# A change to a kernel

A Trainium2 kernel in raw Bass. Each change is traced through the code before it is run; then its result is given, and at the end why.

## The inputs

From the reference program:

~~~python
D_MODEL = 2048
BATCH = 1
SEQ = 512
DEPTH = 1
DEC_BATCH = 8
DEC_SEQ = 4
PAST_LEN = 4096
PAGE_SIZE = 128
D_MIX = D_MODEL
D_GLA = D_MIX // 2
GLA_HEADS = 4
GLA_DK = D_GLA // 2 // GLA_HEADS
GLA_DV = D_GLA // GLA_HEADS
GLA_RANK = 16
GLA_TAU = 16.0
GLA_CHUNK = 64
D_CONV = D_MIX // 4
CONV_W = 3
D_CM = D_MIX // 4
CM_HEADS = 4
CM_HD = D_CM // CM_HEADS
CM_CHUNK = 128
D_FF = ((8 * D_MODEL + 3 * 256 - 1) // (3 * 256)) * 256
EPS = 1e-6
IN_SIZES = (GLA_HEADS * GLA_DK, GLA_HEADS * GLA_DK, D_GLA, D_GLA, GLA_RANK,
            D_CONV, D_CONV, D_CONV, D_CM, D_CM)
D_IN = sum(IN_SIZES)
kernel_name = "hybrid_gla_shortconv_chunkmlp_step"
_drawn_inputs = setup_inputs
def setup_inputs(seed: int = 0) -> dict:
    key = jax.random.key(seed)
    ks = jax.random.split(key, 24)
    nrm = lambda k, s: jax.random.normal(k, s, dtype=jnp.float32)
    return {
        "x_prompt": nrm(ks[0], (BATCH, SEQ, D_MODEL)),
        "x_sample": nrm(ks[1], (DEC_BATCH, DEC_SEQ, D_MODEL)),
        "state_gla": nrm(ks[2], (DEPTH, DEC_BATCH, GLA_HEADS, GLA_DK, GLA_DV)),
        "state_conv": nrm(ks[3], (DEPTH, DEC_BATCH, CONV_W - 1, D_CONV)),
        "norm1_g": 1.0 + 0.05 * nrm(ks[4], (DEPTH, D_MODEL)),
        "w_in": nrm(ks[5], (DEPTH, D_MODEL, D_IN)) * D_MODEL ** -0.5,
        "w_a2": nrm(ks[6], (DEPTH, GLA_RANK, GLA_HEADS * GLA_DK)) * GLA_RANK ** -0.5,
        "b_a": 0.1 * nrm(ks[7], (DEPTH, GLA_HEADS * GLA_DK)),
        "gla_g": 1.0 + 0.05 * nrm(ks[8], (DEPTH, D_GLA)),
        "conv_w": nrm(ks[9], (DEPTH, CONV_W, D_CONV)) * CONV_W ** -0.5,
        "conv_b": 0.01 * nrm(ks[10], (DEPTH, D_CONV)),
        "cm_ln_g": 1.0 + 0.05 * nrm(ks[11], (DEPTH, D_CM)),
        "cm_ln_b": 0.01 * nrm(ks[12], (DEPTH, D_CM)),
        "cm_ws": 0.1 * nrm(ks[13], (DEPTH, CM_HEADS, CM_CHUNK, CM_CHUNK)),
        "cm_bs": 1.0 + 0.1 * nrm(ks[14], (DEPTH, CM_HEADS, CM_CHUNK)),
        "w_out": nrm(ks[15], (DEPTH, D_MIX, D_MODEL)) * D_MIX ** -0.5,
        "norm2_g": 1.0 + 0.05 * nrm(ks[16], (DEPTH, D_MODEL)),
        "w_gate": nrm(ks[17], (DEPTH, D_MODEL, D_FF)) * D_MODEL ** -0.5,
        "w_up": nrm(ks[18], (DEPTH, D_MODEL, D_FF)) * D_MODEL ** -0.5,
        "w_down": nrm(ks[19], (DEPTH, D_FF, D_MODEL)) * D_FF ** -0.5,
        "final_g": 1.0 + 0.05 * nrm(ks[20], (D_MODEL,)),
    }
def setup_inputs(seed=0):
    import zlib
    import numpy as np
    out = dict(_drawn_inputs(seed))
    spreads = {}
    factors = {'gla_g': 3.239, 'conv_b': 8.0, 'cm_ln_b': 5.759, 'cm_bs': 3.194, 'norm2_g': 2.826}
    for name, (base, spread) in spreads.items():
        noise = np.random.default_rng([zlib.crc32(name.encode()), seed]).standard_normal(out[name].shape)
        drawn = base * np.exp(spread * noise) if base else spread * noise
        out[name] = __import__('jax').numpy.asarray(drawn.astype(out[name].dtype))
    for name, factor in factors.items():
        out[name] = (out[name] * factor).astype(out[name].dtype)
    return out
~~~

## The kernel

This version passes the check below. Parts that the changes do not touch are left out, as marked.

~~~python
import math
from contextlib import ExitStack
import concourse.bass as bass
from concourse import mybir
F32 = mybir.dt.float32
F32R = mybir.dt.float32r
I32 = mybir.dt.int32
ALU = mybir.AluOpType
ACT = mybir.ActivationFunctionType
P = 128
D = 2048
KT = D // P
TP = 512
DB, DS = 8, 4
TS = DB * DS
T = TP + TS
QB = P + DS
TH = T // 2
HEADS, DK, DV, RANK = 4, 128, 256, 16
CHUNK = 64
KZ = 6 * RANK + 2
NCHUNK = TP // CHUNK
PAIRS = NCHUNK // 2
DFF = 5632
FT = DFF // P
EPS = 1e-6
T_Q, T_CV, T_CONV, T_CU, T_R, N_IN = 1, 17, 21, 33, 37, 39
HK = KT // 2
CH = HK * P
RING = 4
SHIFT = 4
BACKWARD = (2, 5)
RAW = 2
NP = 7
NR = 3
NQ = NR + 6
HQ = 6
Q_ORDER = (0, 1, 2, 3, 4, None, 5, 6)
NPQ = len(Q_ORDER)
C_Q = 10
C_T = C_Q + NPQ * NQ
C_OUT = C_T + 2 * (N_IN - T_CV)
MIX_SINGLE_AT = C_OUT - 6
HP = HK // 2
PAIRS_H = (3, 3, 4, 4, 4, 4)
PAIR_AT = tuple(sum(PAIRS_H[:c]) for c in range(len(PAIRS_H)))
NCH = len(PAIRS_H)
BATCHES = KT // 4
C_B = C_OUT + NP * BATCHES
C_ST = C_B + KT
NS = FT + NCH * BATCHES
HID_FORM = (0, 3, 6, 1, 4, 2, 5)
TAIL = NS - BATCHES
C11, C22, C12, C21 = range(4)
PARTS = ((0, 1), (1, 1), (0, 0), (1, 0))
HELD = TAIL - 1
HELD_ORDER = (0, 1, 2, 5, 4)
LAST_ORDER = HELD_ORDER + (3, 3, 6, 6)
T_OF = (0, 3, 1, 2)
T_LAST = HK - 1
MIX_ORDER = list(range(4, 12)) + list(range(12, KT)) + list(range(4))
HEAD_ORDER = (2, 3, 1, 0)
# ... lines 63 to 73 stand in the diff
ON_AT = tuple(C_T + i for i in (31, 32.5, 34, 35.5))
R_AT = C_T + 36
Z_BANK = (0, 1, 2, 3, 3)
WARM = 14
NV_OUT = 10
SPLIT_AT = {1: 2, 7: 3, 11: 4, 15: 5}
V_G1, V_G2, V_GF, V_GLA, V_CW, V_CB, V_LG, V_LB, NV = 0, 16, 32, 48, 56, 68, 72, 76, 80
A_KINDS = ("var1", "vt", "z", "b", "mu", "var_cm", "vvt", "p", "s", "on")
V_KINDS = A_KINDS + ("kdt", "zc", "qs")
def has_part(kinds, piece):
    return piece[0] in kinds and (kinds is V_KINDS or piece[0] != "s" or piece[1] == 1)
def mixer_plan():
    plan = {}
    for kind, places in (("var1", (VAR1_AT,)), ("z", Z_AT), ("b", B_AT), ("kdt", (KDT_AT,)), ("qs", QS_AT),
                         ("mu", (MU_AT,)), ("var_cm", (VAR_CM_AT,)), ("vvt", (VVT_AT,)), ("zc", ZC_AT), ("vt", VT_AT),
                         ("p", P_AT), ("s", S_AT), ("on", ON_AT)):
        for i, c in enumerate(places):
            plan.setdefault(c, []).append((kind, i))
    order = [piece for c in sorted(plan) for piece in plan[c]]
    return plan, order
def tile_of(c):
    return c // 2 if c < C_Q else T_CV + (c - C_T) // 2
class Count:
    def __init__(self):
        self.n = 0
    def up(self):
        self.n += 1
        return self.n
def build(nc, xT, w_alr, w_in, w_kv, w_kc, w_oa, w_out, w_gu, w_d4, w_d3, vecs, wa2, wm, wsbd, bs, s0, cbuf, ident, tri, maskA, maskS,
          bmask, yT, gla_p, gla_s, conv_o, cmv):
    with ExitStack() as ctx:
        def sb(name, shape, dt=F32):
            return ctx.enter_context(nc.sbuf_tensor(name, shape, dt))
        def sem(name):
            return ctx.enter_context(nc.semaphore(name))
        vec = sb("vec", [P, NV])
        idn = sb("idn", [P, P])
        onesf = sb("onesf", [P, P])
        rstd = sb("rstd", [P, T])
        tmp = sb("tmp", [P, 2, T])
        one = sb("one", [1, 1])
        cst = sb("cst", [P, 4, 2 + 2 * DB])
        w_raw = sb("w_raw", [P, RAW, CH])
        w_hi = sb("w_hi", [P, RING, CH + SHIFT], F32R)[:, :, 0:CH]
        w_lo = sb("w_lo", [P, RING, CH + SHIFT], F32R)[:, :, 0:CH]
        with nc.sbuf_tensor("y_first", [P, 4, HK, TH], F32) as y_first:
            pass
        op_hi = sb("op_hi", [P, KT, T], F32R)
        op_lo = sb("op_lo", [P, KT, T], F32R)
        with ExitStack() as late:
            late.enter_context(nc.sbuf_tensor("trunk_head", [P, 9, T], F32))
            hf_hi = late.enter_context(nc.sbuf_tensor("hf_hi", [P, NP, TH], F32R))
            hf_lo = late.enter_context(nc.sbuf_tensor("hf_lo", [P, NP, TH], F32R))
        trunk = sb("trunk", [P, KT, T])
        with nc.sbuf_tensor("y_second", [P, 4, HK, TH], F32) as y_second:
            pass
        with ExitStack() as late:
            sg_hi = late.enter_context(nc.sbuf_tensor("sg_hi", [P, 3, HK, TH], F32R))
            sg_lo = late.enter_context(nc.sbuf_tensor("sg_lo", [P, 3, HK, TH], F32R))
            hst = late.enter_context(nc.sbuf_tensor("hst", [P, 4, T], F32))
            w_22 = late.enter_context(nc.sbuf_tensor("w_22", [P, CH], F32))
            w_12 = late.enter_context(nc.sbuf_tensor("w_12", [P, CH], F32))
            w_s = late.enter_context(nc.sbuf_tensor("w_s", [P, CH], F32))
        with ExitStack() as late:
            th = late.enter_context(nc.sbuf_tensor("th", [P, 4, HQ, TH], F32R))
            tl = late.enter_context(nc.sbuf_tensor("tl", [P, 4, HQ, TH], F32R))
            alr_b = late.enter_context(nc.sbuf_tensor("alr_b", [P, T], F32))
            kv_22 = late.enter_context(nc.sbuf_tensor("kv_22", [P, HQ * P], F32))
            kv_12 = late.enter_context(nc.sbuf_tensor("kv_12", [P, HQ * P], F32))
            kv_s = late.enter_context(nc.sbuf_tensor("kv_s", [P, HQ * P], F32))
            kv_c = late.enter_context(nc.sbuf_tensor("kv_c", [P, CH], F32))
        with ExitStack() as states:
            s0_hi = states.enter_context(nc.sbuf_tensor("s0_hi", [P, 2, 4 * DV], F32R))
            s0_lo = states.enter_context(nc.sbuf_tensor("s0_lo", [P, 2, 4 * DV], F32R))
        with ExitStack() as late:
            late.enter_context(nc.sbuf_tensor("mix_head", [P, KT, T], F32))
            fa_hi = late.enter_context(nc.sbuf_tensor("fa_hi", [P, 3, HP, TH], F32R))
            fa_lo = late.enter_context(nc.sbuf_tensor("fa_lo", [P, 3, HP, TH], F32R))
        mix = sb("mix", [P, KT, T])
        kd = sb("kd", [P, 4, HEADS * DK])
# ... lines 154 to 254 left out
        post_v = sem("post_v")
# ... lines 256 to 350 left out
        def parts(kinds, piece):
            return sum(has_part(kinds, p) for p in order[:number(piece)])
# ... lines 353 to 411 left out
        def _(sp):
# ... lines 413 to 451 left out
            def store_s0(i):
                sp.wait_ge(post_v, parts(V_KINDS, ("s", i + 2)))
                sp.dma_start(s0_dram(gla_s, i), S0[:, i % 2, :]).then_inc(s0_out[i % 2], 16)
            def load_s0(i, again=0):
# ... lines 456 to 459 left out
                else:
                    sp.wait_ge(chunk_done, C_T)
# ... lines 462 to 496 left out
            for c in range(C_T, C_OUT):
                if c == C_T + 6:
                    sp.wait_ge(chunk_done, C_T)
                    sp.dma_start(wa2s, wa2).then_inc(wa_in, 16)
                if c == C_T + 14:
# ... lines 502 to 504 left out
                if c == C_T + 15:
# ... lines 506 to 513 left out
                if c == P_AT[-1] + 10:
                    sp.wait_ge(post_v, parts(V_KINDS, ("p", PAIRS - 1)))
# ... lines 516 to 526 left out
                if c == C_T:
                    sp.wait_ge(lo_ready, split_q(NPQ * (NQ - 1) + 4))
                    sp.dma_start(w_raw[:, 0, :], w_in[2 * 4]).then_inc(w_landed[0], 16)
                elif c == C_T + 1:
                    sp.wait_ge(s_kv_made, 4 * NQ - 1)
                    sp.dma_start(w_raw[:, 1, :], w_in[2 * 4 + 1]).then_inc(w_landed[1], 16)
                else:
                    load(c, w_in[c - C_T + 2 * 4], c)
# ... lines 535 to 673 left out
            nc.gpsimd.affine_select(out=wsb[:], in_=wsb[:], compare_op=ALU.is_ge, fill=0.0, base=0,
                                    pattern=[[0, 4], [1, TS]], channel_multiplier=-1).then_inc(zeroed, 1)
            for i, a in enumerate((1, 0)):
                pool.wait_ge(factor, i + 1)
                pool.wait_ge(y_scaled, KT + 4 * i)
                for k in range(NV_OUT, KT, 2):
                    y = trunk[:, k:k + 2, a * TH:(a + 1) * TH]
                    nc.gpsimd.tensor_tensor(y_out[a][k // HP][:, k % HP:k % HP + 2, :], y, rstd[:, a * TH:(a + 1) * TH].unsqueeze(1).to_broadcast([P, 2, TH]),
                                            ALU.mult).then_inc(out_p, 1)
        @block.scalar
        def _(act):
            own, took = Count(), Count()
            def chain(ins):
                ins.then_inc(a_own, 1)
                act.wait_ge(a_own, own.up())
            def load_tables(function):
                chain(nc.scalar.activation(one[:], one[:], function))
            def load_log():
                nc.scalar.preload_act_table_set("natural_log_exp_and_others")
            def take():
                act.wait_ge(v_to_a, took.up())
            def split_hi(c, slot):
                act.wait_ge(w_landed[slot % RAW], landed(c, slot))
                if not isinstance(c, int) or c >= 6:
                    act.wait_ge(chunk_done, c - 3)
                nc.scalar.copy(w_hi[:, slot % RING, :], w_raw[:, slot % RAW, :]).then_inc(hi_ready, 1)
            act.dma_start(vec[:], vecs).then_inc(consts_in, 16)
            act.dma_start(w_raw[:, 0, 0:CH // 2], w_in[0][:, 0:CH // 2]).then_inc(first_in, 16)
            act.wait_ge(zeroed, 1)
            load_tables(ACT.Sqrt)
            act.wait_ge(consts_in, 16)
            for k in range(KT):
                if k in (0, 2):
                    act.wait_ge(x_single[k // 2], 16)
                else:
                    act.wait_ge(x_in[k // 2], 16)
                nc.scalar.mul(op_hi[:, k, :], trunk[:, k, :], vec[:, V_G1 + k:V_G1 + k + 1]).then_inc(op_h, 1)
                if k == 0:
                    act.wait_ge(first_in, 16)
                    nc.scalar.copy(w_hi[:, 2, 0:CH // 2], w_raw[:, 0, 0:CH // 2]).then_inc(first_hi, 1)
                elif k == 1:
                    act.wait_ge(alr_w_in, 16)
                    act.wait_ge(zeroed, 3)
                    nc.scalar.copy(alw[:, :, 0:RANK], al_raw.rearrange("p (k m) -> p k m", k=KT)).then_inc(alr_hi, 1)
                    act.wait_ge(w_landed[0], landed(2, 2))
                    nc.scalar.copy(w_hi[:, 2, CH // 2:], w_raw[:, 0, CH // 2:]).then_inc(hi_ready, 1)
                elif k in SPLIT_AT:
                    split_hi(SPLIT_AT[k], SPLIT_AT[k])
            def early(out, src):
                nc.scalar.copy(two(out), src).then_inc(acc_free, 1)
            def t_hi_kv(i):
                at, end = GROUPS[i]
                act.wait_ge(kvt_made, 3 * (i + 1))
                nc.scalar.copy(th[:, :, at:end, :], xg[:, at:end, :, :].rearrange("p i b t -> p b i t")).then_inc(kvt_h, 1)
            act.wait_ge(alr_w, 1)
            for k in range(KT):
                if k >= 2:
                    act.wait_ge(sq_add, k - 1)
                nc.scalar.activation(tmp[:, k % 2, :], trunk[:, k, :], ACT.Square).then_inc(sq_done, 1)
                if k < 2 * HQ:
                    act.wait_ge(op_rdy, k + 1)
                    nc.scalar.mul(trunk[:, k, :], trunk[:, k, :], vec[:, V_G1 + k:V_G1 + k + 1]).then_inc(x_scaled, 1)
                if k == HK:
                    split_hi(6, 6)
                    act.wait_ge(chunk_done, 4)
                    early(alr, g23[0:2 * RANK, :, 0:TH])
                    early(q_first, accv(1))
                if k in (9, 12):
                    split_hi(4 + k // 3, 4 + k // 3)
                if k == 13:
                    act.wait_ge(chunk_done, 6)
                    act.wait_ge(kvt_rdy, 1)
                    early(qT[:, 1, :], accv(2))
                if k in (7, 11):
                    t_hi_kv(k // 4 - 1)
            def split_s0_hi(i):
                act.wait_ge(s0_in[i % 2], 16 * (i // 2 + 1))
                if i >= 2:
                    act.wait_ge(inter, number(("qs", i - 2)))
                if i == 0:
# ... lines 754 to 759 stand in the diff
                for e in range(2):
                    nc.scalar.activation(osq[:, e, :], mix[:, 2 * HEAD_ORDER[h] + e, :], ACT.Square).then_inc(osq_a, 1)
            def post(kind, i):
                if kind in ("z", "var_cm", "on"):
                    load_log()
                act.wait_ge(inter, number((kind, i)))
                last = None
                if kind == "var1":
                    last = nc.scalar.activation(two(rstd[:]), g01[:, :, 0:TH], ACT.Sqrt, bias=EPS, scale=1.0 / D)
                elif kind == "vt":
                    if i:
                        last = nc.scalar.copy(v[:, 4 * i - 2:4 * i, :, :], g23[:].rearrange("p a (j e) -> p a j e", j=4))
                elif kind == "z":
                    js = range(4) if i == 0 else (4,)
                    rows = P if i == 0 else TS
                    for j in js:
                        last = nc.scalar.activation(loga[0:rows, j, :], g[Z_BANK[j]][0:rows, :], ACT.Abs)
                    chain(last)
                    for j in js:
                        last = nc.scalar.activation(loga[0:rows, j, :], loga[0:rows, j, :], ACT.Exp, scale=-1.0)
                    chain(last)
                    for j in js:
                        last = nc.scalar.activation(loga[0:rows, j, :], loga[0:rows, j, :], ACT.Ln, bias=1.0)
                        if j < 3:
                            last.then_inc(a_to_v, 1)
                elif kind == "b":
                    w = 4 * (P if i < 4 else TS)
                    nc.scalar.activation(ex_p[:, 0:w], g[0][:, 0:w], ACT.Exp).then_inc(a_to_v, 1)
                    nc.scalar.activation(ex_n[:, 0:w], g[0][:, 0:w], ACT.Exp, scale=-1.0).then_inc(a_to_v, 1)
                    take()
                    last = nc.scalar.activation(ex_g[:, 0:w], ex_g[:, 0:w], ACT.Exp)
                elif kind == "mu":
                    for h in range(4):
                        take()
                        if h >= 2:
                            act.wait_ge(cm_add, h - 1)
                        last = nc.scalar.activation(cmq[:, h % 2, :], mix[:, 12 + h, :], ACT.Square)
                        if h < 3:
                            last.then_inc(cm_sq, 1)
                elif kind == "var_cm":
                    chain(nc.scalar.activation(two(lnb[:]), g23[:, :, 0:TH], ACT.Ln, bias=EPS, scale=1.0 / (4 * P)))
                    last = nc.scalar.activation(lnb[:], lnb[:], ACT.Exp, scale=-0.5)
                elif kind == "vvt":
                    act.wait_ge(post_v, parts(V_KINDS, ("var_cm", 0)))
                    act.dma_start(cmv, mix[:, 12:16, TP:T]).then_inc(cmv_out, 16)
                    nc.scalar.copy(vvt[:, 2, :], g[2])
                    last = nc.scalar.copy(vvt[:, 3, :], g[3])
                elif kind == "p":
                    last = nc.scalar.copy(mix[:, 0:8, P * i:P * (i + 1)],
                                          g01[:].rearrange("p a (s t) -> p (a s) t", s=4))
                elif kind == "s":
                    if i == 1:
                        nc.scalar.copy(vs4[0:TS, :], vs)
                        nc.scalar.copy(vs4[2 * TS:3 * TS, :], vs).then_inc(a_to_v, 1)
                        last = nc.scalar.copy(mix[:, 0:8, TP:T], g[0][:, 0:8 * TS].rearrange("p (s t) -> p s t", s=8))
                elif kind == "on":
                    chain(nc.scalar.activation(two(orstd), g01[:, :, 0:TH], ACT.Ln, bias=EPS, scale=1.0 / DV))
                    last = nc.scalar.activation(orstd, orstd, ACT.Exp, scale=-0.5)
                if last is None:
                    last = act.nop()
                last.then_inc(post_a, 1)
                if kind == "on" and i < 3:
                    out_squares(i + 1)
            def evac(t):
                if T_CV <= t < T_CONV:
                    take()
                    m = mix[:, 12 + t - T_CV, :]
                    nc.scalar.activation(m, m, ACT.Gelu).then_inc(gelu_done, 1)
                elif t >= T_CU:
                    gate_tile(t - T_CU, ACT.Gelu if t < T_R else ACT.Silu)
            def op_hi_tile(k):
                if k < KT - 2:
                    act.wait_ge(mix_done, k - 3)
                act.wait_ge(chunk_done, C_OUT)
                nc.scalar.copy(op_hi[:, k, :], mix[:, MIX_ORDER[k], :]).then_inc(op_h, 1)
            def mix_single_hi():
                act.wait_ge(mix_done, 4)
                act.wait_ge(front_done, 2 * NR)
                act.wait_ge(post_v, parts(V_KINDS, order[-1]))
                act.wait_ge(inter, number(order[-1]))
# ... lines 840 to 923 left out
            for i in range(4):
# ... lines 925 to 927 left out
                split_hi(C_T + i, C_T + i)
            for c in range(C_T, C_OUT):
# ... lines 930 to 947 left out
                if c == OSQ_AT:
                    act.wait_ge(post_v, parts(V_KINDS, ("p", PAIRS - 1)))
                    act.wait_ge(post_a, parts(A_KINDS, ("p", PAIRS - 1)))
                    out_squares(0)
                split_hi(c + 4, c + 4)
                if c == R_AT:
                    act.wait_ge(r_in, 16)
                    for i in range(2 * NR):
                        nc.scalar.activation(trunk[:, KT - 2 * NR + i, :], trunk[:, KT - 2 * NR + i, :], ACT.Silu)\
# ... lines 957 to 1028 left out
            def silu_gate(q):
                act.wait_ge(gate_in, q + 1)
                nc.scalar.activation(gate, gate, ACT.Silu).then_inc(gate_act, 1)
# ... lines 1032 to 1080 left out
            load_tables(ACT.Sqrt)
# ... lines 1082 to 1129 left out
            for s in range(1, NS - 1):
                for idx in range(NP if s != HELD else len(HELD_ORDER)):
# ... lines 1132 to 1138 left out
                    if s <= FT:
                        if idx == 0 and s >= 3 and s % 2:
                            hidden_t_hi(s - 2)
                        if s == 1 and idx == 1:
                            std()
                            load_tables(ACT.Silu)
# ... lines 1145 to 1194 left out
        def _(pe):
# ... lines 1196 to 1259 left out
            def piece(kind, i):
# ... lines 1261 to 1270 left out
                elif kind == "var_cm":
                    before = order[:number(("mu", 0))]
                elif (kind, i) == ("s", 0):
                    before = order[:number(("var_cm", 0))]
                if (kind, i) == ("zc", 0):
                    pe.wait_ge(post_v, parts(V_KINDS, ("vvt", 0)))
                elif any(p[0] in V_KINDS for p in before):
                    pe.wait_ge(post_v, sum(p[0] in V_KINDS for p in before))
# ... lines 1279 to 1301 left out
                elif kind == "mu":
                    pe.wait_ge(cm_sum, 3)
                    last = ones_product(g23, lnb[:])
                elif kind == "var_cm":
# ... lines 1306 to 1432 left out
            for c in range(C_T, C_OUT):
# ... lines 1434 to 1607 left out
        def _(dve):
# ... lines 1609 to 1722 left out
            def post(kind, i):
                dve.wait_ge(inter, number((kind, i)))
                last = None
                if kind == "var1":
                    dve.wait_ge(post_a, parts(A_KINDS, (kind, i)))
# ... lines 1728 to 1730 left out
                elif kind == "z":
                    for j in (range(4) if i == 0 else (4,)):
# ... lines 1733 to 1735 left out
                        else:
                            dve.wait_ge(post_a, parts(A_KINDS, (kind, i)))
# ... lines 1738 to 1740 left out
                elif kind == "b":
# ... lines 1742 to 1761 left out
                    dve.wait_ge(post_a, parts(A_KINDS, (kind, i)))
# ... lines 1763 to 1770 left out
                        nc.vector.tensor_tensor(heads(ex_g), kT[:, :, tok], heads(ex_g), ALU.mult)
                    last = nc.vector.tensor_tensor(kT[:, :, tok], kT[:, :, tok], heads(ex_n), ALU.mult)
                elif kind == "kdt":
                    chain(kd_out(4))
                    last = nc.vector.tensor_tensor(egp[:, ::2, :], egp[:, ::2, :], egp[:, 1::2, :], ALU.mult)
                elif kind == "mu":
                    for h in range(4):
                        nc.vector.scalar_tensor_tensor(out=two(mix[:, 12 + h, :]), in0=g23[:, :, 0:TH],
                                                       scalar=-1.0 / (4 * P), in1=two(mix[:, 12 + h, :]),
                                                       op0=ALU.mult, op1=ALU.add).then_inc(v_to_a, 1)
                    for h in range(4):
                        if h < 3:
                            dve.wait_ge(cm_sq, h + 1)
                        else:
                            dve.wait_ge(post_a, parts(A_KINDS, (kind, i)))
                        if h == 0:
                            last = nc.vector.tensor_copy(lnb[:], cmq[:, 0, :])
                        else:
                            dve.wait_ge(cm_add, h)
                            last = nc.vector.tensor_tensor(lnb[:], lnb[:], cmq[:, h % 2, :], ALU.add)
                        if h < 3:
                            last.then_inc(cm_add, 1)
                elif kind == "var_cm":
                    dve.wait_ge(post_a, parts(A_KINDS, (kind, i)))
                    for h in range(4):
                        last = nc.vector.scalar_tensor_tensor(out=mix[:, 12 + h, :], in0=mix[:, 12 + h, :],
                                                              scalar=vec[:, V_LG + h:V_LG + h + 1], in1=lnb[:],
                                                              op0=ALU.mult, op1=ALU.mult)
                    chain(last)
                    for h in range(4):
                        last = nc.vector.tensor_scalar(mix[:, 12 + h, :], mix[:, 12 + h, :],
                                                       vec[:, V_LB + h:V_LB + h + 1], None, ALU.add)
                elif kind == "vvt":
                    nc.vector.tensor_copy(vvt[:, 0, :], g[0])
                    last = nc.vector.tensor_copy(vvt[:, 1, :], g[1])
                elif kind == "zc":
                    if i == 0:
                        nc.vector.tensor_copy(vvts[:], g[0][0:TS, :])
                    hs = range(3) if i == 0 else (3,)
                    for h in hs:
                        last = nc.vector.tensor_tensor(
                            mix[:, 12 + h, 0:TP].rearrange("p (j t) -> p j t", j=4),
                            g[(h + 1) % 4].rearrange("p (j t) -> p j t", j=4),
                            bsb[:, h * P:(h + 1) * P].unsqueeze(1).to_broadcast([P, 4, P]), ALU.add)
                    if i == 1:
                        dve.wait_ge(cmv_out, 16)
                        for h in range(4):
                            last = nc.vector.tensor_tensor(
                                mix[:, 12 + h, TP:T].rearrange("p (b t) -> p b t", b=DB),
                                g[1][:, h * TS:(h + 1) * TS].rearrange("p (b t) -> p b t", b=DB),
                                bsb[:, h * P:h * P + DS].unsqueeze(1).to_broadcast([P, DB, DS]), ALU.add)
                elif kind == "vt":
                    if i == 1:
                        nc.vector.tensor_copy(alr_r[2 * RANK:4 * RANK, :], alr)
                        chain(nc.vector.tensor_copy(alr_r[0:2 * RANK, :], alr))
                        nc.vector.memset(f32(alr_r[6 * RANK:KZ, :]), -1.0)
                        nc.vector.tensor_tensor(alr_r[4 * RANK:6 * RANK, :], alr, f32(alr_r[0:2 * RANK, :]),
                                                ALU.subtract)
                    if i == 2:
                        dve.wait_ge(wa_in, 16)
                        dve.wait_ge(mid_in, 16 * 7)
                        chain(nc.vector.tensor_copy(wa2r, wa2s))
                        nc.vector.tensor_tensor(wa2r[2 * RANK:4 * RANK, :], wa2s[2 * RANK:4 * RANK, :],
                                                f32(wa2r[2 * RANK:4 * RANK, :]), ALU.subtract)
                        rows = slice(6 * RANK, KZ)
                        nc.vector.scalar_tensor_tensor(out=wa2r[rows, :], in0=f32(wa2r[rows, :]),
                                                       scalar=idn[rows, KZ - 1:KZ], in1=wa2s[rows, :],
                                                       op0=ALU.mult, op1=ALU.subtract)
                    if i == 0:
                        last = nc.vector.tensor_copy(vs.rearrange("t (a e) -> t a e", a=2), g01[0:TS])
                    else:
                        last = nc.vector.tensor_copy(v[:, 4 * i - 4:4 * i - 2, :, :],
                                                     g01[:].rearrange("p a (j e) -> p a j e", j=4))
                elif kind == "p":
                    for h in range(HEADS):
                        ds = g[2 + h // 2][:, (h % 2) * DV:(h % 2 + 1) * DV]
                        if i == 0:
                            last = nc.vector.tensor_copy(S[:, h, :], ds)
                        else:
                            last = nc.vector.scalar_tensor_tensor(out=S[:, h, :], in0=S[:, h, :],
# ... lines 1851 to 1856 stand in the diff
                        last = nc.vector.tensor_copy(o_tok.rearrange("t (a e) -> t a e", a=2), g01[0:2 * TS])
                elif kind == "s":
                    if i == 0:
                        for r in (0, TS):
                            nc.vector.tensor_copy(ovm[r:r + TS, :].rearrange("s (h t) -> s h t", h=HEADS),
                                                  idn[r:r + TS, r:r + TS].unsqueeze(1).to_broadcast([TS, HEADS, TS]))
                        chain(nc.vector.memset(ATs, 0.0))
                        last = nc.vector.copy_predicated(ATs, mS[2 * TS:], g[2][2 * TS:3 * TS, 0:HEADS * TS])
                    elif i == 1:
                        take()
                        for q in (1, 3):
                            nc.vector.tensor_tensor(vs4[q * TS:(q + 1) * TS, :], vs, f32(vs4[2 * TS:3 * TS, :]),
                                                    ALU.subtract)
                        last = mask_kd(0)
                    else:
                        n = i - 2
                        h, half = n // 2, n % 2
                        dve.wait_ge(s0_in[n % 2], 16 * (4 + n // 2 + 1))
                        if n + 1 < 8:
                            mask_kd(n + 1)
                        for b in range(4):
                            last = nc.vector.scalar_tensor_tensor(
                                out=S0[:, n % 2, b * DV:(b + 1) * DV], in0=S0[:, n % 2, b * DV:(b + 1) * DV],
                                scalar=egs[:, h, 4 * half + b:4 * half + b + 1],
                                in1=g[2 + b // 2][:, (b % 2) * DV:(b % 2 + 1) * DV], op0=ALU.mult, op1=ALU.add)
                elif kind == "on":
                    dve.wait_ge(post_a, parts(A_KINDS, (kind, i)))
                    if i < 3:
                        out_square_sum(i + 1)
                    for e in range(2):
                        m = 2 * HEAD_ORDER[i] + e
                        last = nc.vector.scalar_tensor_tensor(out=mix[:, m, :], in0=mix[:, m, :],
                                                              scalar=vec[:, V_GLA + m:V_GLA + m + 1], in1=orstd,
                                                              op0=ALU.mult, op1=ALU.mult)
                if last is None:
                    last = dve.nop()
                last.then_inc(post_v, 1)
            zpp = zp[:, 0:2 + TP]
            zps = zp[:, 2 + TP:].rearrange("p (b t) -> p b t", b=DB)
            def conv_tile(i):
                nc.vector.tensor_tensor(zpp[:, 2:], tmp[:, 0, 0:TP], tmp[:, 1, 0:TP], ALU.mult)
                nc.vector.tensor_tensor(zps[:, :, 2:], tmp[:, 0, TP:T].rearrange("p (b t) -> p b t", b=DB),
                                        tmp[:, 1, TP:T].rearrange("p (b t) -> p b t", b=DB), ALU.mult)
                chain(nc.vector.tensor_copy(zps[:, :, 0:2], cbs[:, i, :].rearrange("p (b t) -> p b t", b=DB)))
                mp = mix[:, 8 + i, 0:TP]
                ms = mix[:, 8 + i, TP:T].rearrange("p (b t) -> p b t", b=DB)
                for z, m, n in ((zpp, mp, TP), (zps, ms, DS)):
                    def tap(j):
                        return z[:, j:j + n] if n == TP else z[:, :, j:j + n]
                    for j in range(3):
                        w = vec[:, V_CW + 4 * j + i:V_CW + 4 * j + i + 1]
                        if j == 0:
                            chain(nc.vector.tensor_scalar(m, tap(0), w, vec[:, V_CB + i:V_CB + i + 1],
                                                          ALU.mult, ALU.add))
                        else:
                            chain(nc.vector.scalar_tensor_tensor(out=m, in0=tap(j), scalar=w, in1=m,
                                                                 op0=ALU.mult, op1=ALU.add))
                nc.vector.tensor_copy(cst[:, i, 0:2], zpp[:, TP:TP + 2])
                nc.vector.tensor_copy(cst[:, i, 2:].rearrange("p (b t) -> p b t", b=DB), zps[:, :, DS:DS + 2])
            def cm_total(j):
                dve.wait_ge(gelu_done, j)
                if j > 2:
                    dve.wait_ge(cm_sum, j - 2)
                nc.vector.tensor_tensor(lnb[:], mix[:, 12, :] if j == 2 else lnb[:], mix[:, 11 + j, :], ALU.add)\
                    .then_inc(cm_sum, 1)
            def gated(i):
                m = mix[:, 12 + i if i < 4 else i - 4, :]
                dve.wait_ge(silu_r, i + 1)
                nc.vector.tensor_tensor(m, m, tmp[:, i % 2, :], ALU.mult).then_inc(mix_done, 1)
            def evac(t):
                if t < T_CONV:
                    j = t - T_CV
                    normalised(two(mix[:, 12 + j, :]), acc[t % 2])
                    dve.wait_ge(acc_free, t + 1)
                    dve.nop().then_inc(v_to_a, 1)
                    if j >= 2:
                        cm_total(j)
                elif t < T_CU:
                    i, part = divmod(t - T_CONV, 3)
                    if part == 0 and i >= 1:
# ... lines 1937 to 1947 left out
                else:
                    i = t - T_CU
# ... lines 1950 to 2097 left out
            split_lo(C_T, C_T)
# ... lines 2099 to 2104 left out
            split_lo(C_T + 1, C_T + 1)
            kv_outputs(NQ - 1, C12)
            split_lo(C_T + 2, C_T + 2)
            kv_outputs(NQ - 1, C21)
            split_lo(C_T + 3, C_T + 3)
            nc.vector.tensor_tensor(qT[:, 0, :], q_first, rstd[:], ALU.mult)
            nc.vector.tensor_tensor(qT[:, 1:4, :], qT[:, 1:4, :], rstd[:].unsqueeze(1).to_broadcast([P, 3, T]), ALU.mult)
            for c in range(C_T, C_OUT):
                for kind, i in plan.get(c - 0.5, ()):
                    if kind in V_KINDS:
# ... lines 2115 to 2132 left out
                for kind, i in plan.get(c, ()):
                    if kind in V_KINDS:
# ... lines 2135 to 2138 left out
                if c == R_AT + 1:
                    dve.wait_ge(post_v, parts(V_KINDS, ("on", 2)))
# ... lines 2141 to 2525 left out
def kernel(**inputs):
# ... lines 2527 to 2537 left out
    parts, at = [], 0
    for n in (HEADS * DK, HEADS * DK, HEADS * DV, HEADS * DV, RANK, 512, 512, 512, 512, 512):
        parts.append(w[:, at:at + n])
        at += n
    wq, wk, wv, wr, wal, wcb, wcc, wch, wcu, wcv = parts
# ... lines 2543 to 2605 left out
~~~

## The check

Each version is built for the chip and then run in the instruction-level simulator with its race detector on. The run must end, and the outputs must be finite and agree with the reference within bounds. A version can fail by a data race, a semaphore race, a deadlock, NaN or inf, wrong values, a read of memory that it has not written, or a refusal by the build. The simulator fills memory that was never written with NaN and refuses most reads of bytes that still belong to an earlier tile.

## Change 1, to the kernel above

~~~diff
--- before.py
+++ after.py
@@ -63,11 +63,11 @@
 GROUPS = ((0, 2), (2, 4), (4, 6))
 VAR1_AT = 8
 VT_AT = tuple(C_T + i for i in range(3))
-Z_AT = (C_T + 3, C_T + 7)
-B_AT = tuple(C_T + i for i in (5, 6.5, 8, 9.5, 11))
-KDT_AT = C_T + 12.5
+Z_AT = (C_T + 3, C_T + 6)
+B_AT = tuple(C_T + i for i in (5, 7, 8.5, 10, 11.5))
+KDT_AT = C_T + 13
 QS_AT = tuple(C_T + 14 + i for i in range(8))
-MU_AT, VAR_CM_AT, VVT_AT, ZC_AT = C_T + 16.5, C_T + 18.5, C_T + 23, (C_T + 24, C_T + 25)
+MU_AT, VAR_CM_AT, VVT_AT, ZC_AT = C_T + 17.5, C_T + 19.5, C_T + 23, (C_T + 24, C_T + 25)
 S_AT = (C_T + 20, C_T + 22) + tuple(C_T + i for i in (26.5, 27.5, 28.5, 29.5, 30.5, 32, 33, 34.5))
 P_AT = tuple(C_T + 26 + i for i in range(4))
 OSQ_AT = C_T + 29
@@ -754,6 +754,8 @@
                     act.wait_ge(inter, number(("kdt", 0)))
                 nc.scalar.copy(s0_hi[:, i % 2, :], S0[:, i % 2, :]).then_inc(s0_split_h, 1)
             def gate_tile(i, function):
+                if i == T_R - T_CU:
+                    load_tables(ACT.Silu)
                 take()
                 nc.scalar.activation(tmp[:, i % 2, :], tmp[:, i % 2, :], function).then_inc(silu_r, 1)
             def out_squares(h):
@@ -1851,6 +1853,8 @@
                                                                   scalar=egp[:, 2 * i, h:h + 1], in1=ds,
                                                                   op0=ALU.mult, op1=ALU.add)
                 elif kind == "qs":
+                    if i in (4, 6):
+                        dve.wait_ge(post_v, parts(V_KINDS, (("mu", 0) if i == 4 else ("var_cm", 0))))
                     if i % 2 and i < 7:
                         last = query_blocks(i // 2 + 1)
                     if i == 7:
~~~

### Trace

1. Hunks in order.
 - Places: `Z_AT` second 89 to 88; `B_AT` from 87, 88.5, 90, 91.5, 93 to 87, 89, 90.5, 92, 93.5; `KDT_AT` 94.5 to 95; `MU_AT` 98.5 to 99.5; `VAR_CM_AT` 100.5 to 101.5 (C_T = 10 + 8*9 = 82). These steer `order`, banks g0..g3, `post_a`, `post_v`, `inter`.
 - `gate_tile`: at i = 37 - 33 = 4, `load_tables(ACT.Silu)` on `one`, `a_own`.
 - DVE `qs`: for i = 4 and 6 a wait on `post_v`.

2. Order by hand. Old: z0, b0, b1, z1, b2, b3, b4, kdt, qs0, qs1, qs2, mu, qs3, qs4, var_cm, qs5, qs6, s0, qs7. New: z0, b0, z1, b1, b2, b3, b4, kdt, qs0..qs3, mu, qs4, qs5, var_cm, qs6, s0, qs7. At 102 the kind list puts qs before s, so qs6 still precedes s0. All new places are whole or half, and the DVE loop has `plan.get(c - 0.5, ())` and `plan.get(c, ())`, so no piece is dropped there.

3. Can z1 before b1 upset a count? z1 runs only j = 4, so `if j < 3: last.then_inc(a_to_v, 1)` adds nothing, and DVE takes the `else` with `parts(A_KINDS, (kind, i))`, which follows `order`. b keeps two `a_to_v` increments each and one `take()`. z1 fills `loga[:, 4]` from bank 3, while ACT's b exponentials read g[0]. The hidden b lines and PE's z/b waits (lines 1261-1270, 1742-1761) could involve bank 3; they are left out.

4. Does b1 at 89 alter the `v_to_a` order? Gelu tiles 17..20 cover chunks 82..89, two per tile, and also use `take()`. b0 at the odd place 87 already met a tile end in the same iteration; b1 at 89 meets one the same way. If DVE and ACT share an order of evac and piece at 87, they share it at 89. The bodies of those loop iterations are left out; no mismatch is visible.

5. mu and var_cm banks. mu writes g23 through `ones_product(g23, lnb[:])`. For var_cm PE's `before` is `order[:number(("mu", 0))]`, which now includes qs3 as well; DVE posts qs3 before mu, so the count is reachable. For s0 `before` ends at var_cm, so g2 is rewritten only after var_cm's readers. The printed qs7 read is `g01[0:2 * TS]`, which does not use g23.

6. Can a nop post early? For even qs, `last` stays None and `dve.nop()` increments `post_v`. The Trainium skill's PSUM page says a nop's increment can fire while earlier engine work is still in flight. Old qs4 followed qs3, an engine instruction, and old qs6 followed qs5. New qs4 directly follows mu, and new qs6 directly follows var_cm. PE's qs4 need not have waited for mu's post, so without more the nop could overtake mu's last increment, making a count PE reads ambiguous. The added `dve.wait_ge(post_v, parts(V_KINDS, ("mu", 0)))` stands before the nop, and the var_cm wait does so at qs6. Closed by those two waits.

7. Can these self-waits hang? At qs4 DVE has already issued every V piece through mu, each with one `last.then_inc(post_v, 1)`; `parts` counts exactly those. The same holds for var_cm at qs6. They finish without any later DVE instruction. qs0 and qs2 keep their predecessors kdt and qs1. qs3, qs5 and qs7 still use engine work.

8. Query blocks. qs3 calls `query_blocks(2)` and qs5 `query_blocks(3)`, after `inter` reports that qs. Moving mu from before qs3 to after it changes no index or reader. mu's `take()` calls match its four `v_to_a` increments, and cmq alternation keeps `cm_sq`/`cm_add`.

9. kdt at 95 precedes qs0 at 96. `split_s0_hi(0)` waits `inter` for kdt; if ACT called it before posting b4 (now 93.5, iteration 94) it would deadlock. The calling line is left out. SP's printed wait in `load_s0` is only `chunk_done` at C_T. This remains the unproven spot.

10. `load_tables(ACT.Silu)`: the same helper already ran with Sqrt on `one`, behind `zeroed`, so the bytes are written. `chain` increments `a_own` and waits on its own count; no other engine is needed. The following `take()` is unchanged, and the real function is still passed to the activation. It only moves a table load ahead of the wait.

11. vvt at 105 still follows var_cm at 101.5, `cmv` still waits for its post, and s1 at 104 keeps its neighbours.

12. No fault is shown. The riskiest new arrangement is qs4's nop right after mu, closed by `dve.wait_ge(post_v, ...)`; the residue is hidden ACT/PE scheduling around b4, kdt and bank 3. The forecast is a pass.

Verdict before the run: it passes the check (chance of passing: 80 in 100).

### Result

The version passed the check. It also gave the right result on a Trainium2 chip.

## Why change 1 passed

A near version failed with a semaphore race:

~~~text
SemaphoreRace: PE (I-8208) waits for semaphore $130 post_v >= 20, which can be met by DVE (I-17273) (incremented it to 20) and also by DVE (I-17276) (incremented it to 21): on hardware the wait may pass after either.
~~~

From that version to this one:

~~~diff
--- before.py
+++ after.py
@@ -1854,6 +1854,6 @@
                                                                   op0=ALU.mult, op1=ALU.add)
                 elif kind == "qs":
-                    if i == 4:
-                        dve.wait_ge(post_v, parts(V_KINDS, ("mu", 0)))
+                    if i in (4, 6):
+                        dve.wait_ge(post_v, parts(V_KINDS, (("mu", 0) if i == 4 else ("var_cm", 0))))
                     if i % 2 and i < 7:
                         last = query_blocks(i // 2 + 1)
~~~

The weak place is an even `qs` piece on DVE. It issues no engine work, so `last = dve.nop()` carries its `post_v` increment. The Trainium skill's PSUM page says a nop's increment can fire while earlier engine work is in flight. It then counts in place of the piece before it.

In the new order DVE's pieces count: `var1` 1, `vt` 2 to 4, z0 5, b0 6, z1 7, b1 to b4 8 to 11, `kdt` 12, qs0 to qs3 13 to 16, `mu` 17, qs4 18, qs5 19, `var_cm` 20, qs6 21. The near version had the wait only at qs4. PE's `before = order[:number(("var_cm", 0))]` for `("s", 0)` gives exactly 20, so it is likely the wait in the message; by this count DVE's 20 is `var_cm` and 21 the nop of qs6. The message gives the fault: on hardware that one wait may pass after either increment.

`if i in (4, 6)` now makes DVE wait for `post_v` to reach 17 before qs4's nop and 20 before qs6's. Before the change qs3 followed `mu` and qs5 followed `var_cm`, and these odd pieces take `last = query_blocks(i // 2 + 1)` instead of a nop. The waits cannot hang: DVE has already issued every piece they count.

The trace in hindsight. The forecast was right. Step 6 decided it: it named both nops, the pieces they newly follow and both waits, and step 7 showed that the waits can be met. The near run confirms the qs6 half of step 6; no run of a version without the qs4 wait is shown. Steps 3, 4 and 9 left bank 3, the loop bodies and the place of `split_s0_hi(0)` open because those lines are left out. The passing check and the correct chip result leave no failure seen there, though the hidden lines stay unread. Step 12 ranked qs4's nop as riskiest, while the near run failed with the qs6 wait missing.

To carry over. When a reordering puts a piece that signals by `nop` right after a piece whose semaphore count another engine waits on, check that the `nop` is ordered after that engine's wait or after the increments the wait counts, for instance because the issuing engine first waits for that earlier count itself. Recount the semaphore in the new order to find which exact values are waited on.
